# Moving one weight chunk's residual subtraction per expert pass from the Vector engine to GpSimd, with a new semaphore and adjusted counts

A Trainium2 kernel in raw Bass, reviewed for correctness before it was run.

## The reference

~~~python
import math
import jax, jax.numpy as jnp
from jax import lax
import numpy as np
D_MODEL = 1024
BATCH = 1
SEQ = 1024
DEPTH = 1
GRID_W = 64
CONV_W = 512
CONV_K = 3
N_HEADS = 8
HEAD_DIM = 64
ATTN_W = N_HEADS * HEAD_DIM
WIN_R = 8
WIN_C = 16
Q_ROWS = 8
Q_COLS = 16
K_COLS = 32
N_CBLK = GRID_W // Q_COLS
NEG_INF = -1e30
N_BRANCH = 2
PROJ_W = 3 * CONV_W + 3 * ATTN_W + N_BRANCH * D_MODEL
N_EXPERTS = 32
TOP_K = 4
D_EXPERT = D_MODEL
SWIGLU_ALPHA = 1.702
SWIGLU_LIMIT = 7.0
MOE_BLOCK = 128
NORM_EPS = 1e-6
kernel_name = "hybrid_shortconv_natten_moe_block"
def rms_norm(x, g):
    xf = x.astype(jnp.float32)
    y = xf * lax.rsqrt(jnp.mean(xf * xf, axis=-1, keepdims=True) + NORM_EPS)
    return (y * g.astype(jnp.float32)).astype(x.dtype)
def short_conv_mixer(x_in, b_gate, c_gate, conv_w):
    u = c_gate * x_in
    up = jnp.pad(u, ((0, 0), (1, 1), (0, 0)))
    conv = conv_w[0] * up[:, :-2] + conv_w[1] * up[:, 1:-1] + conv_w[2] * up[:, 2:]
    return b_gate * conv
def grid_layout(rows):
    wr = min(WIN_R, rows)
    qr = math.gcd(rows, Q_ROWS)
    kr = min(rows, qr + wr)
    n_rb = rows // qr
    rs = np.clip(np.arange(rows) - wr // 2, 0, rows - wr)
    cs = np.clip(np.arange(GRID_W) - WIN_C // 2, 0, GRID_W - WIN_C)
    q_rows = np.arange(rows).reshape(n_rb, qr)
    q_cols = np.arange(GRID_W).reshape(N_CBLK, Q_COLS)
    key_rows = np.clip(q_rows[:, 0] - wr // 2, 0, rows - kr)[:, None] + np.arange(kr)
    key_cols = np.clip(q_cols[:, 0] - WIN_C // 2, 0, GRID_W - K_COLS)[:, None] + np.arange(K_COLS)
    kr_b = key_rows[:, None, None, None, :, None]
    qr_b = q_rows[:, None, :, None, None, None]
    kc_b = key_cols[None, :, None, None, None, :]
    qc_b = q_cols[None, :, None, :, None, None]
    valid = ((kr_b >= rs[qr_b]) & (kr_b < rs[qr_b] + wr)
             & (kc_b >= cs[qc_b]) & (kc_b < cs[qc_b] + WIN_C))
    ridx = np.clip(kr_b - qr_b + WIN_R - 1, 0, 2 * WIN_R - 2)
    cidx = np.clip(kc_b - qc_b + WIN_C - 1, 0, 2 * WIN_C - 2)
    return qr, key_rows, key_cols, valid, ridx, cidx
def neighbourhood_attention(q, k, v, rpb):
    b, s, h, hd = q.shape
    rows = s // GRID_W
    qr, key_rows, key_cols, valid, ridx, cidx = grid_layout(rows)
    n_rb = rows // qr
    qg = q.reshape(b, n_rb, qr, N_CBLK, Q_COLS, h, hd)
    ridx_g = key_rows[:, :, None, None]
    cidx_g = key_cols[None, None, :, :]
    kg = k.reshape(b, rows, GRID_W, h, hd)[:, ridx_g, cidx_g]
    vg = v.reshape(b, rows, GRID_W, h, hd)[:, ridx_g, cidx_g]
    bias = jnp.where(jnp.asarray(valid), rpb[:, ridx, cidx].astype(jnp.float32), NEG_INF)
    scores = jnp.einsum('biajchd,bikjlhd->bhijackl', qg, kg,
                        preferred_element_type=jnp.float32) * (HEAD_DIM ** -0.5) + bias[None]
    probs = jax.nn.softmax(scores.reshape(*scores.shape[:-2], -1), axis=-1).reshape(scores.shape)
    out = jnp.einsum('bhijackl,bikjlhd->biajchd', probs.astype(v.dtype), vg)
    return out.reshape(b, s, h * hd)
def moe_ffn(h, w_router, b_router, w_gate, b_gate, w_up, b_up, w_down, b_down):
    b, s, d = h.shape
    n_tok = b * s
    n_asg = n_tok * TOP_K
    xt = h.reshape(n_tok, d)
    logits = jnp.dot(xt, w_router, preferred_element_type=jnp.float32) + b_router.astype(jnp.float32)
    top_v, top_i = lax.top_k(logits, TOP_K)
    gates = jax.nn.softmax(top_v, axis=-1)
    e_flat = top_i.reshape(n_asg).astype(jnp.int32)
    tok_flat = jnp.arange(n_asg, dtype=jnp.int32) // TOP_K
    order = jnp.argsort(e_flat)
    e_sorted = e_flat[order]
    tok_sorted = tok_flat[order]
    g_sorted = gates.reshape(n_asg)[order]
    counts = jnp.zeros((N_EXPERTS,), jnp.int32).at[e_flat].add(1)
    group_start = jnp.cumsum(counts) - counts
    padded = (counts + MOE_BLOCK - 1) // MOE_BLOCK * MOE_BLOCK
    padded_end = jnp.cumsum(padded)
    padded_start = padded_end - padded
    dest = padded_start[e_sorted] + jnp.arange(n_asg, dtype=jnp.int32) - group_start[e_sorted]
    n_blocks = -(-n_asg // MOE_BLOCK) + N_EXPERTS
    n_rows = n_blocks * MOE_BLOCK
    row_token = jnp.zeros((n_rows,), jnp.int32).at[dest].set(tok_sorted)
    row_gate = jnp.zeros((n_rows,), jnp.float32).at[dest].set(g_sorted)
    block_expert = jnp.minimum(
        jnp.searchsorted(padded_end, jnp.arange(n_blocks, dtype=jnp.int32) * MOE_BLOCK, side='right'),
        N_EXPERTS - 1).astype(jnp.int32)
    def expert_block(args):
        idx, gate, e = args
        xb = xt[idx]
        g = jnp.minimum(xb @ w_gate[e] + b_gate[e], SWIGLU_LIMIT)
        u = jnp.clip(xb @ w_up[e] + b_up[e], -SWIGLU_LIMIT, SWIGLU_LIMIT)
        act = g * jax.nn.sigmoid(SWIGLU_ALPHA * g) * (u + 1)
        y = act @ w_down[e] + b_down[e]
        return y * gate[:, None].astype(y.dtype)
    y_rows = lax.map(expert_block, (row_token.reshape(n_blocks, MOE_BLOCK),
                                    row_gate.reshape(n_blocks, MOE_BLOCK),
                                    block_expert)).reshape(n_rows, d)
    y = jax.ops.segment_sum(y_rows, row_token, num_segments=n_tok)
    return y.reshape(b, s, d).astype(h.dtype)
def setup_inputs(seed: int = 0) -> dict:
    key = jax.random.key(seed)
    ks = jax.random.split(key, 20)
    f32 = jnp.float32
    nrm = lambda k, shape, scale: jax.random.normal(k, shape, f32) * scale
    L, D, E, F = DEPTH, D_MODEL, N_EXPERTS, D_EXPERT
    return {
        'x': nrm(ks[0], (BATCH, SEQ, D), 1.0),
        'norm_mix': 1.0 + nrm(ks[1], (L, D), 0.01),
        'w_in': nrm(ks[2], (L, D, PROJ_W), D ** -0.5),
        'conv_w': nrm(ks[3], (L, CONV_K, CONV_W), CONV_K ** -0.5),
        'w_out_conv': nrm(ks[4], (L, CONV_W, D), CONV_W ** -0.5),
        'q_norm': 1.0 + nrm(ks[5], (L, HEAD_DIM), 0.01),
        'k_norm': 1.0 + nrm(ks[6], (L, HEAD_DIM), 0.01),
        'rpb': nrm(ks[7], (L, N_HEADS, 2 * WIN_R - 1, 2 * WIN_C - 1), 0.02),
        'w_out_attn': nrm(ks[8], (L, ATTN_W, D), ATTN_W ** -0.5),
        'w_o': nrm(ks[9], (L, D, D), D ** -0.5),
        'norm_ffn': 1.0 + nrm(ks[10], (L, D), 0.01),
        'w_router': nrm(ks[11], (L, D, E), D ** -0.5),
        'b_router': nrm(ks[12], (L, E), 0.01),
        'w_gate': nrm(ks[13], (L, E, D, F), D ** -0.5),
        'b_gate': nrm(ks[14], (L, E, F), 0.01),
        'w_up': nrm(ks[15], (L, E, D, F), D ** -0.5),
        'b_up': nrm(ks[16], (L, E, F), 0.01),
        'w_down': nrm(ks[17], (L, E, F, D), F ** -0.5),
        'b_down': nrm(ks[18], (L, E, D), 0.01),
    }
def reference(x, norm_mix, w_in, conv_w, w_out_conv, q_norm, k_norm, rpb, w_out_attn, w_o,
              norm_ffn, w_router, b_router, w_gate, b_gate, w_up, b_up, w_down, b_down):
    b, s, d = x.shape
    split_points = [CONV_W, 2 * CONV_W, 3 * CONV_W,
                    3 * CONV_W + ATTN_W, 3 * CONV_W + 2 * ATTN_W, 3 * CONV_W + 3 * ATTN_W,
                    3 * CONV_W + 3 * ATTN_W + D_MODEL]
    for l in range(DEPTH):
        h = rms_norm(x, norm_mix[l])
        proj = h @ w_in[l]
        x_in, b_g, c_g, q, k, v, gate_a, gate_b = jnp.split(proj, split_points, axis=-1)
        y_conv = short_conv_mixer(x_in, b_g, c_g, conv_w[l]) @ w_out_conv[l]
        q = rms_norm(q.reshape(b, s, N_HEADS, HEAD_DIM), q_norm[l])
        k = rms_norm(k.reshape(b, s, N_HEADS, HEAD_DIM), k_norm[l])
        v = v.reshape(b, s, N_HEADS, HEAD_DIM)
        y_attn = neighbourhood_attention(q, k, v, rpb[l]) @ w_out_attn[l]
        mixed = jax.nn.sigmoid(gate_a) * y_conv + jax.nn.sigmoid(gate_b) * y_attn
        x = x + mixed @ w_o[l]
        h = rms_norm(x, norm_ffn[l])
        x = x + moe_ffn(h, w_router[l], b_router[l], w_gate[l], b_gate[l],
                        w_up[l], b_up[l], w_down[l], b_down[l])
    return x
_drawn_inputs = setup_inputs
def setup_inputs(seed=0):
    import zlib
    import numpy as np
    out = dict(_drawn_inputs(seed))
    spreads = {}
    factors = {'q_norm': 7.264,
     'k_norm': 8.0,
     'rpb': 17.458,
     'b_gate': 8.0,
     'b_up': 21.606,
     'b_down': 8.0}
    for name, (base, spread) in spreads.items():
        noise = np.random.default_rng([zlib.crc32(name.encode()), seed]).standard_normal(out[name].shape)
        drawn = base * np.exp(spread * noise) if base else spread * noise
        out[name] = __import__('jax').numpy.asarray(drawn.astype(out[name].dtype))
    for name, factor in factors.items():
        out[name] = (out[name] * factor).astype(out[name].dtype)
    return out
~~~

## The kernel before

This version passed the check below.

Parts that the change does not touch are left out, as marked.

~~~python
from contextlib import ExitStack
import numpy as np
import concourse.bass as bass
from concourse import mybir
F32 = mybir.dt.float32
F32R = mybir.dt.float32r
BF16 = mybir.dt.bfloat16
I32 = mybir.dt.int32
U32 = mybir.dt.uint32
ALU = mybir.AluOpType
ACT = mybir.ActivationFunctionType
AX = mybir.AxisListType
P = 128
D = 1024
S = 1024
KT = D // P
TT = S // P
CONV = 512
HEADS, HD = 8, 64
GRID_W, ROWS = 64, S // 64
WIN_R, WIN_C = 8, 16
QR, QC = 8, 16
KR, KC = 12, 32
KEYS = KR * KC
ROW_BASE = [0, 4]
COL_BASE = [0, 8, 24, 32]
COL_VAR = [0, 1, 1, 2]
BIG = 1e30
E, TOPK = 32, 4
SLOTS = 160
PICKS = 2 * P
MAX_PASSES = E + S * TOPK // SLOTS
NT = MAX_PASSES + 4
DUMMY = S
ROWS_OUT = S + 2 * P
EPS = 1e-6
LIMIT, ALPHA = 7.0, 1.702
GU_CHUNKS = 8
D_CHUNKS = 4
PASS_CHUNKS = GU_CHUNKS + D_CHUNKS
CH = 2048
RING = 6
NSLOT = PASS_CHUNKS
SPLIT = 6
QD = 256
QT = 32
MSLOT = 4
WIN = 15 * 63 + 48
def layout(np_inputs):
# ... lines 50 to 57 left out
    return {
# ... lines 59 to 61 left out
        "qkgain": np.stack([np.tile(a["k_norm"][0], 2), np.tile(a["q_norm"][0], 2)], 1),
# ... lines 63 to 83 left out
def build(nc, A, out):
    ctx = ExitStack()
    with ctx:
        def sem(name):
            return ctx.enter_context(nc.semaphore(name))
        def sb(name, shape, dt=F32, where=ctx):
            return where.enter_context(nc.sbuf_tensor(name, shape, dt))
        psum = ctx.enter_context(nc.psum_tensor("psum", [P, 8 * 512], F32))
        bank = [psum[:, 512 * i:512 * i + 512] for i in range(8)]
        h2_rows = nc.dram_tensor("h2_rows", [ROWS_OUT, D], F32).ap()
        bias_parts = nc.dram_tensor("bias_parts", [3, 3, E, D], BF16).ap()
# ... lines 95 to 147 left out
        HALF = [slice(0, 512), slice(512, 1024)]
# ... lines 149 to 268 left out
        x_in = [sem(f"x_in{i}") for i in range(2)]
        w_in = [sem(f"w_in{i}") for i in range(MSLOT)]
        xsq = sem("xsq"); xvar = sem("xvar"); xrs = sem("xrs"); xnorm = sem("xnorm")
        xtr = sem("xtr"); xev = sem("xev")
        proj = sem("proj")
        qsq = sem("qsq"); qred = sem("qred"); qvar = sem("qvar"); qrs = sem("qrs"); qnorm = sem("qnorm"); qtr = sem("qtr"); qev = sem("qev")
        gain_ok = sem("gain_ok"); gain_in = sem("gain_in")
        vev = sem("vev"); v_moved = sem("v_moved")
        win_in = sem("win_in"); bias_ok = sem("bias_ok")
        sc = sem("sc"); smin = sem("smin"); sexp = sem("sexp"); sinv = sem("sinv"); snorm = sem("snorm")
        ptr = sem("ptr"); pev = sem("pev"); pvd = sem("pvd"); oev = sem("oev")
        uev = sem("uev"); cmul = sem("cmul"); cconv = sem("cconv"); bmul = sem("bmul")
        mtile = sem("mtile"); msig = sem("msig"); h_hi_ok = sem("h_hi_ok"); h_lo_ok = sem("h_lo_ok"); gate_hi_ok = sem("gate_hi_ok"); gate_lo_ok = sem("gate_lo_ok"); mmul = sem("mmul"); madd = sem("madd"); mhi = sem("mhi"); mixd = sem("mixd")
        yo_hi_ok = sem("yo_hi_ok"); yo_lo_ok = sem("yo_lo_ok"); merge_hi_ok = sem("merge_hi_ok"); merge_lo_ok = sem("merge_lo_ok"); wo_hi_ok = sem("wo_hi_ok"); wo_lo_ok = sem("wo_lo_ok")
        e_mm = sem("e_mm"); xe_in = [sem(f"xe_in{i}") for i in range(2)]; e_x1 = sem("e_x1"); e_sq = sem("e_sq"); e_var = sem("e_var"); e_rs = sem("e_rs")
        e_xn = sem("e_xn"); e_tr = sem("e_tr"); e_ht = sem("e_ht"); e_pt = sem("e_pt"); e_cp = sem("e_cp"); fold_ok = sem("fold_ok"); e_lg = sem("e_lg"); e_lc = sem("e_lc"); e_mx = sem("e_mx"); e_ix = sem("e_ix")
        x1_out = [sem(f"x1_out{i}") for i in range(2)]; h2_out = [sem(f"h2_out{i}") for i in range(2)]
        f_dve = sem("f_dve"); f_nm = sem("f_nm"); f_exp = sem("f_exp"); f_pe = sem("f_pe"); f_bf = sem("f_bf"); f_gate = sem("f_gate"); f_slot = sem("f_slot"); f_col = sem("f_col"); f_row = sem("f_row"); table_ok = sem("table_ok"); f_first = sem("f_first"); f_num = sem("f_num")
        bias_ld = sem("bias_ld"); bias_dv = sem("bias_dv"); bias_st = sem("bias_st"); rows_ok = sem("rows_ok")
        g_w = [sem(f"g_w{i}") for i in range(NSLOT)]
        first_lo = sem("first_lo")
        g_warm = sem("g_warm"); g_hi = sem("g_hi"); g_lo = sem("g_lo"); g_chunk = sem("g_chunk"); g_small = sem("g_small")
        g_bgu = sem("g_bgu"); g_bd = sem("g_bd")
        g_gu = sem("g_gu"); g_ev = sem("g_ev"); g_sig = sem("g_sig"); g_mul = sem("g_mul"); g_act = sem("g_act")
        g_atr = sem("g_atr"); g_ahi = sem("g_ahi"); g_alo = sem("g_alo"); g_d = sem("g_d"); g_y = sem("g_y")
        g_xtr = sem("g_xtr"); g_xhi = sem("g_xhi"); g_xlo = sem("g_xlo")
        g_base = sem("g_base"); g_col = sem("g_col"); g_pick = sem("g_pick"); g_imm = sem("g_imm"); g_ich = sem("g_ich"); g_rows = sem("g_rows")
        g_shift = sem("g_shift"); g_copy = sem("g_copy"); g_free = sem("g_free")
        g_gat = sem("g_gat"); g_gatb = sem("g_gatb"); g_sc = sem("g_sc"); g_scb = sem("g_scb")
        held = sem("held")
        items = []
        wk = A["w_in"].rearrange("(k p) n -> p k n", p=P)
        for c0 in (2560, 2048, 1536):
            for kh in range(2):
                items.append([(wk[:, 4 * kh:4 * kh + 4, c0:c0 + 512], 0, 4, 512)])
        for j in range(4):
            items.append([(wk[:, :, P * j:P * j + P], 0, 8, P), (wk[:, :, 1024 + P * j:1024 + P * j + P], 1024, 8, P)])
            items.append([(wk[:, :, 512 + P * j:512 + P * j + P], 0, 8, P)])
        woc = A["w_oc"].rearrange("(k p) n -> p k n", p=P)
        woa = A["w_oa"].rearrange("(k p) n -> p k n", p=P)
        for d in (*range(8), *range(8)):
            items.append([(wk[:, :, 3072 + P * d:3072 + P * d + P], 0, 8, P), (wk[:, :, 4096 + P * d:4096 + P * d + P], 1024, 8, P)])
            items.append([(woc[:, :, P * d:P * d + P], 0, 4, P), (woa[:, :, P * d:P * d + P], 512, 4, P)])
# ... lines 312 to 314 left out
        NI = len(items)
# ... lines 316 to 319 left out
        IT_CONV, IT_MERGE, IT_WO = 6, 14, 46
# ... lines 321 to 334 left out
        NCONST = 7
        pairs = HEADS // 2 * 8
        CSTEPS = 24 * KT
# ... lines 338 to 344 left out
        LAST_USE = [0, 2, 3, 4, 6, 7]
        def chunk_at(p, c0):
            return 12 * p + c0, c0 % NSLOT, c0 % SPLIT, p + c0 // NSLOT
        def raw_of(c0):
            slot = c0 % NSLOT
            return ring[:, slot, :] if slot < RING else late_raw[:, slot - RING, :]
        def lo_of(c0):
            slot = NSLOT - 1 if c0 == 0 else c0 % NSLOT
            return ring_lo[:, slot, :] if slot < RING else late_lo[:, slot - RING, :]
        def hold(e, s, value):
            e.wait_ge(s, value)
            e.sem_inc(held, 1)
        block = ctx.enter_context(nc.Block())
        @block.sync
        def _(e):
# ... lines 360 to 406 left out
            def load_gate_up(p, c0, k, ex):
                _, slot, _, _ = chunk_at(p, c0)
                for j, w in enumerate((wg, wu)):
                    src = w[:, bass.ds(ex, 1), k:k + 1, :].rearrange("p e k n -> p (e k n)")
                    e.dma_start(raw_of(c0)[:, D * j:D * j + D], src).then_inc(g_w[slot], 16)
            for t in range(TT):
                if t == 0:
# ... lines 414 to 430 left out
            def load_down(p, c0, c, ex):
                _, slot, _, _ = chunk_at(p, c0)
                for j in range(2):
                    src = wd[:, bass.ds(ex, 1), 2 * c + j:2 * c + j + 1, :].rearrange("p e k n -> p (e k n)")
                    e.dma_start(raw_of(c0)[:, D * j:D * j + D], src).then_inc(g_w[slot], 16)
            def load_bias_gu(ex):
                e.dma_start(brow_gu[0:3, :].rearrange("i (j n) -> i j n", j=2),
                            bias_parts[0:2, :, bass.ds(ex, 1), :].rearrange("j i e n -> i j (e n)")).then_inc(g_bgu, 16)
                for i in range(1, 4):
                    e.dma_start(brow_gu[QT * i:QT * i + 3, 512 * i:512 * i + 512],
                                bias_parts[i // 2, :, bass.ds(ex, 1), 512 * (i % 2):512 * (i % 2) + 512].rearrange("i e n -> i (e n)")).then_inc(g_bgu, 16)
            def load_bias_d(ex):
                e.dma_start(brow_d[0:3, :], bias_parts[2, :, bass.ds(ex, 1), :].rearrange("i e n -> i (e n)")).then_inc(g_bd, 16)
                e.dma_start(brow_d[QT:QT + 3, 512:D], bias_parts[2, :, bass.ds(ex, 1), 512:D].rearrange("i e n -> i (e n)")).then_inc(g_bd, 16)
            def room(p, c0):
                hold(e, g_chunk, 12 * p + (c0 - NSLOT + 1))
# ... lines 447 to 496 left out
        def _(e):
# ... lines 498 to 536 left out
            for hp in range(HEADS // 2):
# ... lines 538 to 542 left out
                for v in range(6):
                    rb, cv = v // 3, v % 3
                    r0, c0 = (4, 0)[rb], (16, 8, 0)[cv]
                    for i in range(2):
# ... lines 547 to 550 left out
                        e.tensor_tensor(bias[:, 2 * (v % 3) + i, :].rearrange("p (r c) -> p r c", r=KR),
                                        masks[:, v, :].rearrange("p (r c) -> p r c", r=KR),
                                        win[:, i, r0:r0 + KR, c0:c0 + KC], ALU.subtract).then_inc(bias_ok, 1)
            for t in range(TT):
                e.wait_ge(e_var, t + 1)
                e.tensor_tensor(rstd[:, t:t + 1], var[:, t:t + 1], half[:, 0:1], ALU.pow).then_inc(e_rs, 1)
            e.memset(ysb[:, :], 0.0).then_inc(made, 1)
            def first_rest(h):
                e.wait_ge(g_hi, 1)
                cols = slice(D * h, D * h + D)
                e.tensor_tensor(lo_of(0)[:, cols], raw_of(0)[:, cols], w_hi[:, 0, cols].bitcast(F32), ALU.subtract).then_inc(first_lo, 1)
            first_rest(0)
            e.wait_ge(f_slot, 1)
# ... lines 564 to 576 left out
            def gather(n, first):
                hold(e, g_rows, n + 1)
                if not first:
                    hold(e, g_xtr, n)
                e.indirect_dma_start(out=xg[:, :], out_offset=None, in_=h2_rows,
                                     in_offset=bass.IndirectOffsetOnAxis(ap=idx_new[:, 0:1], axis=0)).then_inc(g_gat, 16)
                e.indirect_dma_start(out=xgb[:, :], out_offset=None, in_=h2_quarters,
                                     in_offset=bass.IndirectOffsetOnAxis(ap=idx_new[:, 1:2], axis=0)).then_inc(g_gatb, 16)
            def scatter(n1):
                hold(e, g_y, 2 * n1 + 2)
                e.indirect_dma_start(out=out, out_offset=bass.IndirectOffsetOnAxis(ap=idx_cur[:, 0:1], axis=0),
                                     in_=ys[:, :], in_offset=None, compute_op=ALU.add).then_inc(g_sc, 16)
                e.indirect_dma_start(out=out_quarters, out_offset=bass.IndirectOffsetOnAxis(ap=idx_cur[:, 1:2], axis=0),
                                     in_=ysb[:, :], in_offset=None, compute_op=ALU.add).then_inc(g_scb, 16)
            def scattered(n):
                hold(e, g_sc, 16 * n)
                hold(e, g_scb, 16 * n)
            e.wait_ge(made, 10)
            gather(0, True)
            gather(1, False)
            pick_tokens(2, 4)
            e.wait_ge(table_ok, 1)
            n_loop = e.value_load(table[0:1, 2 * NT:2 * NT + 1], min_val=1, max_val=MAX_PASSES - 1)
            with e.Fori(0, n_loop) as p:
                gather(p + 2, False)
                with e.If(p > 0):
                    scatter(p)
                pick_tokens(p + 3)
                with e.If(p > 0):
                    scattered(p)
                e.sem_inc(g_free, 1)
            for i in range(2):
                scatter(n_loop + i)
                scattered(n_loop + i)
                e.sem_inc(g_free, 1)
            hold(e, g_y, 2 * n_loop + 5)
            e.indirect_dma_start(out=out_quarters, out_offset=bass.IndirectOffsetOnAxis(ap=idx_cur[:, 1:2], axis=0),
                                 in_=ysb[:, :], in_offset=None, compute_op=ALU.add).then_inc(g_scb, 16)
            hold(e, g_y, 2 * n_loop + 6)
            e.indirect_dma_start(out=out, out_offset=bass.IndirectOffsetOnAxis(ap=idx_cur[:, 0:1], axis=0),
                                 in_=ys[:, :], in_offset=None, compute_op=ALU.add).then_inc(g_sc, 16)
            scattered(n_loop + 2)
        @block.scalar
        def _(e):
            e.sem_inc(g_warm, 1)
            e.sem_inc(g_y, 2)
            def x_squares(t):
                e.wait_ge(x_in[t % 2], 16 * (t // 2 + 1))
                if t:
                    e.wait_ge(xsq, t)
# ... lines 627 to 786 left out
            def round_weights(p, c0, fresh):
                at, slot, hs, uses = chunk_at(p, c0)
                if not fresh:
                    e.wait_ge(g_chunk, at - SPLIT + 1)
                e.wait_ge(g_w[slot], 32 * uses + 32)
                e.activation(w_hi[:, hs, :], raw_of(c0), ACT.Copy).then_inc(g_hi, 1)
            def round_rows(n, hi, small, at, at_b):
                e.wait_ge(g_xtr, n + 1)
                e.activation(small[:, :, :].rearrange("p i t -> p (i t)"), bank[at_b][:, 0:PICKS], ACT.Copy)
                for i in range(2):
                    e.activation(hi[:, 4 * i:4 * i + 4, :], bank[at + i][:, :].rearrange("p (k t) -> p k t", k=4), ACT.Copy).then_inc(g_xhi, 1)
            def sigmoid(n, hb):
                hold(e, g_ev, 2 * n + 1)
                with e.If(hb > 0):
                    e.activation(stb[:, :], gtb[:, :], ACT.Sigmoid, scale=ALPHA)
                e.activation(st[:, :], gt[:, :], ACT.Sigmoid, scale=ALPHA).then_inc(g_sig, 1)
            def act_rows(n, hb, at, at_b, hi=aT_hi, small=aTb):
                hold(e, g_atr, n + 1)
                with e.If(hb > 0):
                    e.activation(small[:, :, :].rearrange("p i t -> p (i t)"), bank[at_b][:, 0:PICKS], ACT.Copy)
                for i in range(2):
                    e.activation(hi[:, 4 * i:4 * i + 4, :], bank[at + i][:, :].rearrange("p (k t) -> p k t", k=4), ACT.Copy).then_inc(g_ahi, 1)
            def y_out(n1, hb):
                e.wait_ge(g_free, n1 + 1)
                e.wait_ge(g_shift, n1 + 1)
                e.wait_ge(g_d, n1 + 1)
                e.activation(ys[:, 0:512], bank[4][:, :], ACT.Copy, scale=gate_cur[:, 0:1]).then_inc(g_y, 1)
                with e.If(hb > 0):
                    e.activation(ysb[:, :], bank[7][:, 0:QD], ACT.Copy, scale=gate_cur[:, 1:2])
                e.wait_ge(g_chunk, 12 * n1 + 8)
                e.activation(ys[:, 512:D], bank[5][:, :], ACT.Copy, scale=gate_cur[:, 0:1]).then_inc(g_y, 1)
            copy_logits(TT - 1)
# ... lines 819 to 837 left out
            with e.Fori(0, n_loop) as p:
                e.wait_ge(g_warm, 1 + p)
                e.activation(warm[:, :], half[:, 0:1], ACT.Sigmoid).then_inc(g_warm, 1)
                hb = e.value_load(table[0:1, bass.ds(p + NT, 1)], min_val=0, max_val=1)
                hbn = e.value_load(table[0:1, bass.ds(p + (NT + 1), 1)], min_val=0, max_val=1)
# ... lines 843 to 885 left out
        def _(e):
# ... lines 887 to 902 left out
            def row_terms():
# ... lines 904 to 920 left out
                e.tensor_scalar(row_step[:, 0:1], row_base[:, 0:1], -1.0, None, ALU.mult).then_inc(rows_ok, 1)
                e.tensor_tensor(row_step[:, 1:2], quarter[:, 3:4], row_base[:, 1:2], ALU.subtract).then_inc(rows_ok, 1)
            def moe_bias(i):
                if i == 0:
                    e.wait_ge(bias_ld, 48)
                    e.tensor_copy(bias_bf[0], bias_in).then_inc(bias_dv, 1)
                elif i < 4:
                    e.wait_ge(bias_dv, 2 * i - 1)
                    e.tensor_tensor(bias_rest, bias_in if i == 1 else bias_rest, bias_bf[i - 1], ALU.subtract).then_inc(bias_dv, 1)
                    e.wait_ge(bias_dv, 2 * i)
                    e.tensor_copy(bias_bf[i], bias_rest).then_inc(bias_dv, 1)
            def rest_of_front(it):
                e.wait_ge(front_hi_ok, it + 1)
                e.tensor_tensor(front_lo(it), ring[:, it % MSLOT, :], front_hi(it).bitcast(F32), ALU.subtract).then_inc(front_lo_ok, 1)
            def rest_of_tile(n):
                t, (hi, lo) = n % TT, front_tile(n)
                e.wait_ge(tile_hi, n)
                e.tensor_tensor(lo, hT[:, :, P * t:P * t + P], hi.bitcast(F32), ALU.subtract).then_inc(tile_lo, 1)
            x_evac(0)
            rest_of_front(0)
# ... lines 941 to 1043 left out
            def rest_of_gate_weights(n):
                e.wait_ge(gate_hi_ok, n + 1)
                s = (IT_MERGE + 2 * n) % MSLOT
                e.tensor_tensor(ring_lo[:, s, :], ring[:, s, :], gate_hi[:, n % 2, :].bitcast(F32), ALU.subtract).then_inc(gate_lo_ok, 1)
            def rest_of_merge_weights(n):
                e.wait_ge(merge_hi_ok, n + 1)
                s = (IT_MERGE + 2 * n + 1) % MSLOT
                e.tensor_tensor(ring_lo[:, s, 0:D], ring[:, s, 0:D], merge_hi[:, :].bitcast(F32), ALU.subtract).then_inc(merge_lo_ok, 1)
            def rest_of_rows_in(hf):
                if hf == 0:
                    e.wait_ge(proj, 3 * TT + 23)
                for k in range(KT):
                    e.wait_ge(h_hi_ok, 8 * hf + k + 1)
                    e.tensor_tensor(h_lo[hf][:, k, :], hT[:, k, HALF[hf]], h_hi[hf][:, k, :].bitcast(F32), ALU.subtract).then_inc(h_lo_ok, 1)
            def rest_of_branches(hf):
                for k in range(KT):
                    e.wait_ge(yo_hi_ok, 8 * hf + k + 1)
                    branch = (ypre, oT)[k // 4]
                    e.tensor_tensor(yo_lo[hf][:, k, :], branch[:, k % 4, HALF[hf]], yo_hi[hf][:, k, :].bitcast(F32), ALU.subtract).then_inc(yo_lo_ok, 1)
            def rest_of_out_weights(j):
                e.wait_ge(wo_hi_ok, j + 1)
                s = (IT_WO + j) % MSLOT
                if j < 2:
                    e.tensor_tensor(ring_lo[:, s, :], ring[:, s, :], gate_hi[:, j, :].bitcast(F32), ALU.subtract).then_inc(wo_lo_ok, 1)
                else:
                    e.tensor_tensor(ring_lo[:, s, :].rearrange("p (a n) -> p a n", a=4), ring[:, s, :].rearrange("p (a n) -> p a n", a=4),
                                    wo_hi_late[:, 4 * j - 8:4 * j - 4, :].bitcast(F32), ALU.subtract).then_inc(wo_lo_ok, 1)
            rest_of_gate_weights(0)
            rest_of_rows_in(0)
# ... lines 1073 to 1075 left out
            for n in range(16):
# ... lines 1077 to 1092 left out
                e.wait_ge(mhi, n + 1)
                e.tensor_tensor(mixed_lo[hf][:, d, :], tmp[2], mixed_hi[:, d, HALF[hf]].bitcast(F32), ALU.subtract).then_inc(mixd, 1)
                if n == 7:
                    rest_of_branches(1)
# ... lines 1097 to 1192 left out
            def row_numbers(n, at):
# ... lines 1194 to 1208 left out
                e.sem_inc(g_ich, 1)
            def rest_of_weights(p, c0):
                at, slot, hs, _ = chunk_at(p, c0)
                e.wait_ge(g_hi, at + 1)
                e.tensor_tensor(lo_of(c0), raw_of(c0), w_hi[:, hs, :].bitcast(F32), ALU.subtract).then_inc(g_lo, 1)
            def small_taken(b, groups):
                with e.If(b > 0):
                    hold(e, g_small, groups)
            def rest_of_rows(n, hi, lo, at):
                e.wait_ge(g_xhi, 2 * n + 2)
                for i in range(2):
                    e.tensor_tensor(lo[:, 4 * i:4 * i + 4, :], bank[at + i][:, :].rearrange("p (k t) -> p k t", k=4),
                                    hi[:, 4 * i:4 * i + 4, :].bitcast(F32), ALU.subtract).then_inc(g_xlo, 1)
            def slots_of(n, ex):
                e.tensor_scalar(base[:, :], base[:, :], float(-SLOTS), None, ALU.add).then_inc(g_base, 1)
                e.wait_ge(g_pick, TT * n)
                e.wait_ge(g_base, n)
                e.tensor_scalar(slot_col[:, :, :], slot_of[:, :, bass.ds(ex, 1)], base[:, 0:1], None, ALU.add).then_inc(g_col, 1)
            def evacuate(n, hb, chunks):
                hold(e, g_gu, n + 1)
                with e.If(hb > 0):
                    e.tensor_scalar(gtb[:, :], bank[6][:, 0:QD], LIMIT, None, ALU.min)
                    e.tensor_scalar(utb[:, :], bank[6][:, QD:2 * QD], LIMIT, -LIMIT, ALU.min, ALU.max)
                e.tensor_scalar(gt[:, :], psum[:, 0:D], LIMIT, None, ALU.min).then_inc(g_ev, 1)
                e.wait_ge(g_chunk, chunks)
                e.tensor_scalar(ut[:, :], psum[:, D:2 * D], LIMIT, -LIMIT, ALU.min, ALU.max).then_inc(g_ev, 1)
            def swiglu(n, hb):
                hold(e, g_sig, n + 1)
                with e.If(hb > 0):
# ... lines 1238 to 1243 left out
            def rest_of_act(n, at, hi=aT_hi, lo=aT_lo):
                e.wait_ge(g_ahi, 2 * n + 2)
                for i in range(2):
                    e.tensor_tensor(lo[:, 4 * i:4 * i + 4, :], bank[at + i][:, :].rearrange("p (k t) -> p k t", k=4),
                                    hi[:, 4 * i:4 * i + 4, :].bitcast(F32), ALU.subtract).then_inc(g_alo, 1)
            def shift_rows(n, last):
                e.wait_ge(g_free, n + 2)
# ... lines 1251 to 1331 left out
            for k in range(5, GU_CHUNKS):
                rest_of_weights(0, k)
            n_loop = e.value_load(table[0:1, 2 * NT:2 * NT + 1], min_val=1, max_val=MAX_PASSES - 1)
            hb1 = e.value_load(table[0:1, NT + 1:NT + 2], min_val=0, max_val=1)
            with e.If(hb1 < 1):
                rest_of_weights(0, 8)
            rest_of_rows(1, xT_hi, xT_lo, 4)
            evacuate(0, hb0, GU_CHUNKS)
            with e.If(hb1 > 0):
                hold(e, g_small, 3)
                rest_of_weights(0, 8)
            row_numbers(2, 7)
            with e.Fori(0, n_loop) as p:
                hb = e.value_load(table[0:1, bass.ds(p + NT, 1)], min_val=0, max_val=1)
                hbn = e.value_load(table[0:1, bass.ds(p + (NT + 1), 1)], min_val=0, max_val=1)
                hb2 = e.value_load(table[0:1, bass.ds(p + (NT + 2), 1)], min_val=0, max_val=1)
                exn = e.value_load(table[0:1, bass.ds(p + 3, 1)], min_val=0, max_val=E - 1)
                slots_of(p + 3, exn)
                for k in range(1, 4):
                    rest_of_weights(p, 8 + k)
                swiglu(p, hb)
                small_taken(hbn, 3 * p + 4)
                rest_of_weights(p, 8 + 4)
                for k in range(5, 7):
                    rest_of_weights(p, 8 + k)
                rest_of_act(p, 4)
                for k in range(7, GU_CHUNKS):
                    rest_of_weights(p, 8 + k)
                small_taken(hb, 3 * p + 5)
                for c in range(2):
                    rest_of_weights(p, 16 + c)
                evacuate(p + 1, hbn, 12 * p + 16)
                for c in range(2, 4):
                    rest_of_weights(p, 16 + c)
                rest_of_rows(p + 2, xT_hi, xT_lo, 0)
                shift_rows(p, False)
                small_taken(hb2, 3 * p + 6)
                rest_of_weights(p, 12 + 8)
                row_numbers(p + 3, 3)
            hbm = e.value_load(table[0:1, bass.ds(n_loop + NT, 1)], min_val=0, max_val=1)
            hbe = e.value_load(table[0:1, bass.ds(n_loop + (NT + 1), 1)], min_val=0, max_val=1)
            for k in range(1, 4):
                rest_of_weights(n_loop, 8 + k)
            swiglu(n_loop, hbm)
            small_taken(hbe, 3 * n_loop + 4)
            for k in range(4, 7):
                rest_of_weights(n_loop, 8 + k)
            rest_of_act(n_loop, 4)
            rest_of_weights(n_loop, 8 + 7)
            small_taken(hbm, 3 * n_loop + 5)
            for c in range(2):
                rest_of_weights(n_loop, 16 + c)
            evacuate(n_loop + 1, hbe, 12 * n_loop + 16)
            rest_of_weights(n_loop, 16 + 2)
            swiglu(n_loop + 1, hbe)
            rest_of_weights(n_loop, 16 + 3)
            shift_rows(n_loop, False)
            rest_of_act(n_loop + 1, 0, xT_hi, xT_lo)
            small_taken(hbe, 3 * n_loop + 6)
            for c in range(4, 8):
                rest_of_weights(n_loop, 16 + c)
            shift_rows(n_loop + 1, True)
        @block.tensor
        def _(e):
# ... lines 1396 to 1676 left out
            def small_down(p, c0, b, rows, dst, small=aTb):
                with e.If(b > 0):
                    landed_chunks(p, range(c0, c0 + D_CHUNKS))
                    hold(e, g_ahi, rows)
                    for k in range(KT):
                        off = D * (k % 2)
                        for j in range(4):
                            e.matmul(dst[QT * j:QT * j + QT, 0:QD], small[:, k % 2, QT * (k // 2):QT * (k // 2) + QT],
                                     raw_of(c0 + k // 2)[:, off + QD * j:off + QD * j + QD], start=(k == 0), stop=False)
            def gate_up(p, c0, k, hi=xT_hi, lo=xT_lo, halves=False, aside=None, signals_small=False, numbers=None):
                at, _, hs, _ = chunk_at(p, c0)
                e.wait_ge(g_hi, at + 1)
                for i in range(3):
                    if halves and i == 2:
# ... lines 1691 to 1697 left out
                e.matmul(bank[3][:, :], lo[:, k, :], w_hi[:, hs, 1536:2048], start=False, stop=False)
                if aside:
                    aside()
                if hi is aT_hi and k == 0:
                    e.wait_ge(first_lo, 2)
                e.wait_ge(g_lo, at + 1)
                for i in range(4):
                    ins = e.matmul(bank[i][:, :], hi[:, k, :], lo_of(c0)[:, 512 * i:512 * i + 512], start=False, stop=(k == KT - 1))
                    if signals_small and i == 0:
                        ins.then_inc(g_small, 1)
                    if k == KT - 1 and i == 1:
                        ins.then_inc(g_gu, 1)
                ins.then_inc(g_chunk, 1)
            def gate_up_bias(n, b, ends=True):
                hold(e, g_bgu, 64 * n + 64)
                with e.If(b > 0):
                    for j in range(4):
                        e.matmul(bank[6][QT * j:QT * j + QT, :].rearrange("p (g n) -> p g n", g=2), ones_bf[0:3, 0:QT],
                                 gu_bias[:, :, QD * j:QD * j + QD], start=False, stop=ends)
                for i in range(4):
                    e.matmul(bank[i][:, :], ones_bf[QT * i:QT * i + 3, :], brow_gu[QT * i:QT * i + 3, 512 * i:512 * i + 512], start=False, stop=False)
            def act_transpose(n, hb, at, at_b):
                e.wait_ge(g_act, n + 1)
                hold(e, g_y, 2 * n + 2)
                with e.If(hb > 0):
                    for i in range(2):
                        e.transpose(bank[at_b][:, P * i:P * i + P], utb[:, P * i:P * i + P], ident[:, :])
                for k in range(KT):
                    ins = e.transpose(bank[at + k // 4][:, P * (k % 4):P * (k % 4) + P], ut[:, P * k:P * k + P], ident[:, :])
                ins.then_inc(g_atr, 1)
            def down(p, c0, c, aside=None, signals_small=False):
                at, slot, hs, _ = chunk_at(p, c0)
                e.wait_ge(g_hi, at + 1)
                halves = [(k, h, D * (k % 2) + 512 * h) for k in (2 * c, 2 * c + 1) for h in range(2)]
                for k, h, at0 in halves:
                    e.matmul(bank[4 + h][:, :], aT_hi[:, k, :], w_hi[:, hs, at0:at0 + 512], start=(k == 0), stop=False)
                for k, h, at0 in halves:
                    e.matmul(bank[4 + h][:, :], aT_lo[:, k, :], w_hi[:, hs, at0:at0 + 512], start=False, stop=False)
                if aside:
                    aside()
                e.wait_ge(g_lo, at + 1)
                for n, (k, h, at0) in enumerate(sorted(halves, key=lambda part: part[1])):
                    last = k == KT - 1
                    ins = e.matmul(bank[4 + h][:, :], aT_hi[:, k, :], lo_of(c0)[:, at0:at0 + 512], start=False, stop=last)
                    if signals_small and n == 0:
                        ins.then_inc(g_small, 1)
                    if last and h == 0:
                        ins.then_inc(g_d, 1)
                ins.then_inc(g_chunk, 1)
            def down_bias(n, b):
                hold(e, g_bd, 32 * n + 32)
                with e.If(b > 0):
                    for j in range(4):
                        e.matmul(bank[7][QT * j:QT * j + QT, 0:QD], ones_bf[0:3, 0:QT], brow_d[0:3, QD * j:QD * j + QD], start=False, stop=True)
                for h in range(2):
                    e.matmul(bank[4 + h][:, :], ones_bf[QT * h:QT * h + 3, :], brow_d[QT * h:QT * h + 3, 512 * h:512 * h + 512], start=False, stop=False)
            e.wait_ge(f_first, 1)
            hb0 = e.value_load(first_b[0:1, 0:1], min_val=0, max_val=1)
            rows_transpose(0, 4, 7)
            e.wait_ge(f_gate, TT // 2)
            first_sums(3, bank[6][:, 8:14]).then_inc(g_imm, 1)
            def first_small_and_bias():
                e.wait_ge(g_copy, 1)
# ... lines 1761 to 1764 left out
            for k in range(GU_CHUNKS):
                if k % 4 == 0:
                    e.wait_ge(g_xlo, 1 + k // 4)
                gate_up(0, k, k, aT_hi, aT_lo, aside=first_small_and_bias if k == 0 else second_small if k == 3 else None, signals_small=k in (0, 3))
                if k == 0:
                    ex1 = e.value_load(table[0:1, 1:2], min_val=0, max_val=E - 1)
# ... lines 1771 to 1778 left out
            small_gate_up(0, 8, range(4), hb1, 3, evacuated=1)
            slot_rows(2, ex2, 7, opens=g_small).then_inc(g_imm, 1)
            with e.Fori(0, n_loop) as p:
                e.wait_ge(g_ev, 2 * p + 1)
                e.wait_ge(g_xlo, 2 * p + 4)
                flags = {}
                def load_flags():
                    flags["hbn"] = e.value_load(table[0:1, bass.ds(p + (NT + 1), 1)], min_val=0, max_val=1)
                    flags["hb"] = e.value_load(table[0:1, bass.ds(p + NT, 1)], min_val=0, max_val=1)
                    flags["hb2"] = e.value_load(table[0:1, bass.ds(p + (NT + 2), 1)], min_val=0, max_val=1)
                def third_expert():
                    flags["ex3"] = e.value_load(table[0:1, bass.ds(p + 3, 1)], min_val=0, max_val=E - 1)
                gate_up(p, 8, 0, halves=True, aside=load_flags, numbers=p + 3)
                hbn, hb, hb2 = flags["hbn"], flags["hb"], flags["hb2"]
                def second_rows():
                    small_gate_up(p, 12, range(4, KT), hbn, 2 * p + 3)
                def down_rows():
                    small_down(p, 16, hb, 2 * p + 1, bank[7])
                def next_rows():
                    small_gate_up(p, 20, range(4), hb2, 2 * p + 5)
                for k in range(1, GU_CHUNKS):
                    gate_up(p, 8 + k, k, aside={1: second_rows, 5: down_rows}.get(k), signals_small=k in (1, 5))
                    if k == 3:
                        act_transpose(p, hb, 4, 7)
                        gate_up_bias(p + 1, hbn)
                e.wait_ge(g_alo, 2 * p + 2)
                for c in range(D_CHUNKS):
                    down(p, 16 + c, c, aside={1: third_expert, 2: next_rows}.get(c), signals_small=c == 2)
                    if c == 0:
                        rows_transpose(p + 2, 0, 2)
                    if c == 2:
                        slot_rows(p + 3, flags["ex3"], 3).then_inc(g_imm, 1)
                        down_bias(p, hb)
            hbm = e.value_load(table[0:1, bass.ds(n_loop + NT, 1)], min_val=0, max_val=1)
            hbe = e.value_load(table[0:1, bass.ds(n_loop + (NT + 1), 1)], min_val=0, max_val=1)
            def last_act_transpose():
                hold(e, g_act, n_loop + 2)
                with e.If(hbe > 0):
                    for i in range(2):
                        e.transpose(bank[2][:, P * i:P * i + P], utb[:, P * i:P * i + P], ident[:, :])
                for k in range(KT):
                    ins = e.transpose(bank[k // 4][:, P * (k % 4):P * (k % 4) + P], ut[:, P * k:P * k + P], ident[:, :])
                ins.then_inc(g_atr, 1)
            def last_down():
                def part(c, h):
                    at, slot, hs, _ = chunk_at(n_loop, 20 + c)
                    if h == 0:
                        e.wait_ge(g_lo, at + 1)
                    for k in (2 * c, 2 * c + 1):
                        at0 = D * (k % 2) + 512 * h
                        product(bank[3 + 3 * h][:, :], xT_hi[:, k, :], xT_lo[:, k, :], w_hi[:, hs, at0:at0 + 512], lo_of(20 + c)[:, at0:at0 + 512], k == 0, False)
                def bias(h):
                    e.matmul(bank[3 + 3 * h][:, :], ones_bf[QT * h:QT * h + 3, :], brow_d[QT * h:QT * h + 3, 512 * h:512 * h + 512], start=False, stop=True).then_inc(g_d, 1)
# ... lines 1832 to 1866 left out
_INPUTS = ["x", "nmix", "w_in", "convw", "w_oc", "qkgain", "windows", "w_oa", "w_o", "nffn", "nffnc", "w_r", "b_r",
           "w_gate", "b_gate", "w_up", "b_up", "w_down", "b_down"]
def kernel(**inputs):
# ... lines 1870 to 1875 left out
    aps = {n: nc.dram_tensor(f"in_{n}", arrays[n].shape, mybir.dt.from_np(arrays[n].dtype), kind="ExternalInput").ap()
           for n in _INPUTS + ["masks"]}
    out = nc.dram_tensor("out_rows", [ROWS_OUT, D], F32, kind="ExternalOutput").ap()
# ... lines 1879 to 1882 left out
~~~

## The change

Each expert pass splits every weight chunk into a rounded high part on the Scalar engine and a residual on the Vector engine, so the Vector engine carries a dozen large subtractions per trip. The change gives the residual of the last down-projection chunk (`lo_of(19)`) to GpSimd, which has spare time between `pick_tokens` and `scattered`. GpSimd signals through the new `g_lo_pool`, which `down` waits on through `of_pool`. The Vector engine adds one to `g_lo` with `sem_inc`, so all later thresholds of the form `at + 1` stay as they were.

~~~diff
--- before.py
+++ after.py
@@ -286,9 +286,9 @@
         f_dve = sem("f_dve"); f_nm = sem("f_nm"); f_exp = sem("f_exp"); f_pe = sem("f_pe"); f_bf = sem("f_bf"); f_gate = sem("f_gate"); f_slot = sem("f_slot"); f_col = sem("f_col"); f_row = sem("f_row"); table_ok = sem("table_ok"); f_first = sem("f_first"); f_num = sem("f_num")
         bias_ld = sem("bias_ld"); bias_dv = sem("bias_dv"); bias_st = sem("bias_st"); rows_ok = sem("rows_ok")
         g_w = [sem(f"g_w{i}") for i in range(NSLOT)]
         first_lo = sem("first_lo")
-        g_warm = sem("g_warm"); g_hi = sem("g_hi"); g_lo = sem("g_lo"); g_chunk = sem("g_chunk"); g_small = sem("g_small")
+        g_warm = sem("g_warm"); g_hi = sem("g_hi"); g_lo = sem("g_lo"); g_chunk = sem("g_chunk"); g_small = sem("g_small"); g_lo_pool = sem("g_lo_pool")
         g_bgu = sem("g_bgu"); g_bd = sem("g_bd")
         g_gu = sem("g_gu"); g_ev = sem("g_ev"); g_sig = sem("g_sig"); g_mul = sem("g_mul"); g_act = sem("g_act")
         g_atr = sem("g_atr"); g_ahi = sem("g_ahi"); g_alo = sem("g_alo"); g_d = sem("g_d"); g_y = sem("g_y")
         g_xtr = sem("g_xtr"); g_xhi = sem("g_xhi"); g_xlo = sem("g_xlo")
@@ -601,8 +601,13 @@
                 gather(p + 2, False)
                 with e.If(p > 0):
                     scatter(p)
                 pick_tokens(p + 3)
+                hold(e, g_hi, 12 * p + 20)
+                hb = e.value_load(table[0:1, bass.ds(p + NT, 1)], min_val=0, max_val=1)
+                with e.If(hb > 0):
+                    hold(e, g_small, 3 * p + 5)
+                e.tensor_tensor(lo_of(19), raw_of(19), w_hi[:, 19 % SPLIT, :].bitcast(F32), ALU.subtract).then_inc(g_lo_pool, 1)
                 with e.If(p > 0):
                     scattered(p)
                 e.sem_inc(g_free, 1)
             for i in range(2):
@@ -1360,10 +1365,10 @@
                 small_taken(hb, 3 * p + 5)
                 for c in range(2):
                     rest_of_weights(p, 16 + c)
                 evacuate(p + 1, hbn, 12 * p + 16)
-                for c in range(2, 4):
-                    rest_of_weights(p, 16 + c)
+                rest_of_weights(p, 16 + 2)
+                e.sem_inc(g_lo, 1)
                 rest_of_rows(p + 2, xT_hi, xT_lo, 0)
                 shift_rows(p, False)
                 small_taken(hb2, 3 * p + 6)
                 rest_of_weights(p, 12 + 8)
@@ -1724,9 +1729,9 @@
                         e.transpose(bank[at_b][:, P * i:P * i + P], utb[:, P * i:P * i + P], ident[:, :])
                 for k in range(KT):
                     ins = e.transpose(bank[at + k // 4][:, P * (k % 4):P * (k % 4) + P], ut[:, P * k:P * k + P], ident[:, :])
                 ins.then_inc(g_atr, 1)
-            def down(p, c0, c, aside=None, signals_small=False):
+            def down(p, c0, c, aside=None, signals_small=False, of_pool=None):
                 at, slot, hs, _ = chunk_at(p, c0)
                 e.wait_ge(g_hi, at + 1)
                 halves = [(k, h, D * (k % 2) + 512 * h) for k in (2 * c, 2 * c + 1) for h in range(2)]
                 for k, h, at0 in halves:
@@ -1735,8 +1740,10 @@
                     e.matmul(bank[4 + h][:, :], aT_lo[:, k, :], w_hi[:, hs, at0:at0 + 512], start=False, stop=False)
                 if aside:
                     aside()
                 e.wait_ge(g_lo, at + 1)
+                if of_pool is not None:
+                    e.wait_ge(g_lo_pool, of_pool)
                 for n, (k, h, at0) in enumerate(sorted(halves, key=lambda part: part[1])):
                     last = k == KT - 1
                     ins = e.matmul(bank[4 + h][:, :], aT_hi[:, k, :], lo_of(c0)[:, at0:at0 + 512], start=False, stop=last)
                     if signals_small and n == 0:
@@ -1802,9 +1809,9 @@
                         act_transpose(p, hb, 4, 7)
                         gate_up_bias(p + 1, hbn)
                 e.wait_ge(g_alo, 2 * p + 2)
                 for c in range(D_CHUNKS):
-                    down(p, 16 + c, c, aside={1: third_expert, 2: next_rows}.get(c), signals_small=c == 2)
+                    down(p, 16 + c, c, aside={1: third_expert, 2: next_rows}.get(c), signals_small=c == 2, of_pool=p + 1 if c == 3 else None)
                     if c == 0:
                         rows_transpose(p + 2, 0, 2)
                     if c == 2:
                         slot_rows(p + 3, flags["ex3"], 3).then_inc(g_imm, 1)
~~~

## The check

The check is the build for the chip, then a run in the instruction-level simulator with its race detector on. The run must end, and the outputs must be finite and agree with the reference within bounds. The ways it can end:

A. it passes
B. a data race: two accesses to the same memory (SBUF, PSUM or DRAM) that nothing orders, a PSUM bank conflict among them
C. a semaphore race: a wait that different increments can meet, or an increment or clear that is not ordered with a wait and can change what the wait sees
D. deadlock or hang: instructions wait on each other for ever, whether the build finds the cycle, the simulator stops, or the run times out
E. NaN or inf turns up in an output or on the way
F. wrong values: finite, but they differ from the reference by more than the check allows
G. a read of memory that was never written or still holds another tile's data, or an access out of bounds
H. the build refuses the kernel: no space, an operand or instruction that the hardware rules do not allow, or a check of the builder such as low-precision accumulation
I. the chip stops the program with an error

## The review, before the run

**`g_lo`, the count that changed hands.** Before, every increment of `g_lo` in the loop rode on a subtraction: `e.tensor_tensor(lo_of(c0), ...).then_inc(g_lo, 1)`. Those complete in order, so `g_lo >= at + 1` proved that chunk `at` was ready. Now the Vector engine runs `rest_of_weights(p, 16 + 2)` and then a bare `e.sem_inc(g_lo, 1)`, with no wait between them.

The Trainium skill, in "PSUM — Partial Sum Buffer", states that the sequencer runs semaphore operations itself. It waits only for earlier engine instructions to be dispatched, so such an increment is no completion signal.

Trip 0 in numbers:
- After chunk 17, `g_lo` is 18.
- Chunk 18's subtraction covers 2048 fp32 elements, about 2.3 µs in 1× mode. It should bring 19, and the bare increment should bring 20.
- If the bare increment lands while the subtraction is in flight, it brings 19 itself.
- In `down(0, 18, 2)` the tensor engine executes `e.wait_ge(g_lo, at + 1)` with `at = 18`, so it waits for 19. Either increment can satisfy that wait.
- `c == 2` has no `of_pool`, so nothing else protects `lo_of(18)`. The tensor engine may read it half written.

The same holds at 12p+19 on every trip. Chunk 19 itself is protected, because it also waits on `g_lo_pool`.

Other bare increments are weaker precedents. `held` is never waited on in the code shown. `g_free` follows DMA waits when `p > 0`, and the code shown only ever increments it with `sem_inc`. `sem_inc(g_y, 2)` comes before every producer. The body of `row_numbers`, which ends with `e.sem_inc(g_ich, 1)`, is not shown.

**GpSimd operands, safe.** `hold(e, g_hi, 12 * p + 20)` means chunk 12p+19 has been rounded. The rounding had waited on `g_w[7]`, so the raw load is ordered as well.

**Reuse of slot 7, safe.** The earlier occupant is chunk 12p+7. Rounding chunk 12p+19 waits for `g_chunk >= 12p+14`, so the tensor engine has finished with that occupant. The next load waits on `g_chunk` for chunk 12p+19, which follows `g_lo_pool >= p + 1`.

**`w_hi` half 1, safe.** Chunk 12p+25 overwrites it only after `g_chunk >= 12p+20`.

**Small products on raw weights, safe.** `small_down` runs inside chunk 12p+13. That chunk brings `g_small` to 3p+5, and GpSimd holds on this value under the same `hb` flag. `table` is loaded after `table_ok`.

**`g_lo_pool` count, safe.** There is one increment per trip and the wait is `p + 1`. The tail keeps chunk 19 on the Vector engine in `rest_of_weights(n_loop, 16 + 3)`.

**Deadlock, none found.** GpSimd now waits for the rounding of chunk 12p+19 before it increments `g_free`. That rounding needs the tensor engine through chunk 12p+13. The Vector work for those chunks precedes `shift_rows(p)`, the consumer of `g_free`. `gather(p + 2)` and `scatter(p)` are issued before the new wait. `y_out(p)` depends on the previous GpSimd trip, whose rounding precedes it.

**Build and numerics, safe.** GpSimd touches only SBUF here. `first_rest` already issues this subtraction with the same operand types on the same engine. One more semaphore leaves the count under the 256 on the core, of which some are reserved. The arithmetic is unchanged.

**Least trusted place:** `e.sem_inc(g_lo, 1)` directly after the subtraction of chunk 18. It passes only if the simulator treats that increment as ordered behind the preceding Vector instruction. The code elsewhere waits on its own engine's completions, for example `g_warm` before rewriting `warm`. This suggests the detector does not take same-engine program order as completion. A check of the semaphore would report ambiguous increments; a check of memory alone would report a race on `lo_of(18)`.

A 30%, B 13%, C 47%, D 4%, E 1%, F 3%, G 1%, H 1%, I 0%.

Forecast: C.

## The result

The version failed with a semaphore race.

~~~text
SemaphoreRace: DVE (I-4336) increments semaphore 216:g_lo from 19 to 20 and is not ordered after PE (I-8954)'s wait for it >= 17, which can be met by DVE (I-4314) (incremented it to 17) and also by this update: on hardware the wait may pass after either.
~~~

## The repair

A later version passed the same check. Against the failing version:

~~~diff
--- before.py
+++ after.py
@@ -1361,19 +1361,18 @@
                     rest_of_weights(p, 8 + k)
                 rest_of_act(p, 4)
                 for k in range(7, GU_CHUNKS):
                     rest_of_weights(p, 8 + k)
                 small_taken(hb, 3 * p + 5)
                 for c in range(2):
                     rest_of_weights(p, 16 + c)
                 evacuate(p + 1, hbn, 12 * p + 16)
                 rest_of_weights(p, 16 + 2)
-                e.sem_inc(g_lo, 1)
                 rest_of_rows(p + 2, xT_hi, xT_lo, 0)
                 shift_rows(p, False)
                 small_taken(hb2, 3 * p + 6)
                 rest_of_weights(p, 12 + 8)
                 row_numbers(p + 3, 3)
             hbm = e.value_load(table[0:1, bass.ds(n_loop + NT, 1)], min_val=0, max_val=1)
             hbe = e.value_load(table[0:1, bass.ds(n_loop + (NT + 1), 1)], min_val=0, max_val=1)
             for k in range(1, 4):
                 rest_of_weights(n_loop, 8 + k)
@@ -1699,19 +1698,19 @@
                     e.matmul(bank[i][:, :], lo[:, k, :], w_hi[:, hs, 512 * i:512 * i + 512], start=False, stop=False)
                 if numbers is not None:
                     e.wait_ge(g_rows, numbers)
                 e.matmul(bank[3][:, :], hi[:, k, :], w_hi[:, hs, 1536:2048], start=(k == 0), stop=False)
                 e.matmul(bank[3][:, :], lo[:, k, :], w_hi[:, hs, 1536:2048], start=False, stop=False)
                 if aside:
                     aside()
                 if hi is aT_hi and k == 0:
                     e.wait_ge(first_lo, 2)
-                e.wait_ge(g_lo, at + 1)
+                e.wait_ge(g_lo, 11 * p + (c0 + 1))
                 for i in range(4):
                     ins = e.matmul(bank[i][:, :], hi[:, k, :], lo_of(c0)[:, 512 * i:512 * i + 512], start=False, stop=(k == KT - 1))
                     if signals_small and i == 0:
                         ins.then_inc(g_small, 1)
                     if k == KT - 1 and i == 1:
                         ins.then_inc(g_gu, 1)
                 ins.then_inc(g_chunk, 1)
             def gate_up_bias(n, b, ends=True):
                 hold(e, g_bgu, 64 * n + 64)
@@ -1734,21 +1733,22 @@
                 at, slot, hs, _ = chunk_at(p, c0)
                 e.wait_ge(g_hi, at + 1)
                 halves = [(k, h, D * (k % 2) + 512 * h) for k in (2 * c, 2 * c + 1) for h in range(2)]
                 for k, h, at0 in halves:
                     e.matmul(bank[4 + h][:, :], aT_hi[:, k, :], w_hi[:, hs, at0:at0 + 512], start=(k == 0), stop=False)
                 for k, h, at0 in halves:
                     e.matmul(bank[4 + h][:, :], aT_lo[:, k, :], w_hi[:, hs, at0:at0 + 512], start=False, stop=False)
                 if aside:
                     aside()
-                e.wait_ge(g_lo, at + 1)
                 if of_pool is not None:
                     e.wait_ge(g_lo_pool, of_pool)
+                else:
+                    e.wait_ge(g_lo, 11 * p + (c0 + 1))
                 for n, (k, h, at0) in enumerate(sorted(halves, key=lambda part: part[1])):
                     last = k == KT - 1
                     ins = e.matmul(bank[4 + h][:, :], aT_hi[:, k, :], lo_of(c0)[:, at0:at0 + 512], start=False, stop=last)
                     if signals_small and n == 0:
                         ins.then_inc(g_small, 1)
                     if last and h == 0:
                         ins.then_inc(g_d, 1)
                 ins.then_inc(g_chunk, 1)
             def down_bias(n, b):
@@ -1824,19 +1824,19 @@
                     for i in range(2):
                         e.transpose(bank[2][:, P * i:P * i + P], utb[:, P * i:P * i + P], ident[:, :])
                 for k in range(KT):
                     ins = e.transpose(bank[k // 4][:, P * (k % 4):P * (k % 4) + P], ut[:, P * k:P * k + P], ident[:, :])
                 ins.then_inc(g_atr, 1)
             def last_down():
                 def part(c, h):
                     at, slot, hs, _ = chunk_at(n_loop, 20 + c)
                     if h == 0:
-                        e.wait_ge(g_lo, at + 1)
+                        e.wait_ge(g_lo, 11 * n_loop + (21 + c))
                     for k in (2 * c, 2 * c + 1):
                         at0 = D * (k % 2) + 512 * h
                         product(bank[3 + 3 * h][:, :], xT_hi[:, k, :], xT_lo[:, k, :], w_hi[:, hs, at0:at0 + 512], lo_of(20 + c)[:, at0:at0 + 512], k == 0, False)
                 def bias(h):
                     e.matmul(bank[3 + 3 * h][:, :], ones_bf[QT * h:QT * h + 3, :], brow_d[QT * h:QT * h + 3, 512 * h:512 * h + 512], start=False, stop=True).then_inc(g_d, 1)
                 for c in range(2):
                     part(c, 0)
                     part(c, 1)
                 part(2, 0)
~~~

## Which parts matter

Each of these was run through the same check:

- only the part of the repair at lines 1370 to 1370 (from `e.sem_inc(g_lo, 1)`) of the failing version: deadlocked ("DeadlockException: Deadlock detected! / simulate(): machine quiescent with 15 timeline(s) still parked — deadlock: /   core 0 I-1088: parked on SemWait { wait: SyncWait { sync_type: semaphore, id: 240, ant_name: Some("g_rows"), wait_mode: sem_ge_reg, wait_value: None, wait_reg: Some("Pool_tmp_1085") }, receive_overhead_ns: 8 }")
- the repair without its part at lines 1708 to 1708 (from `e.wait_ge(g_lo, at + 1)`) of the failing version: deadlocked ("DeadlockException: Deadlock detected! / simulate(): machine quiescent with 13 timeline(s) still parked — deadlock: /   core 0 I-1132: parked on SemWait { wait: SyncWait { sync_type: semaphore, id: 215, ant_name: Some("g_hi"), wait_mode: sem_ge_reg, wait_value: None, wait_reg: Some("Pool_tmp_1129") }, receive_overhead_ns: 8 }")
- the repair without its part at lines 1743 to 1746 (from `e.wait_ge(g_lo, at + 1)`) of the failing version: deadlocked ("DeadlockException: Deadlock detected! / simulate(): machine quiescent with 15 timeline(s) still parked — deadlock: /   core 0 I-1088: parked on SemWait { wait: SyncWait { sync_type: semaphore, id: 240, ant_name: Some("g_rows"), wait_mode: sem_ge_reg, wait_value: None, wait_reg: Some("Pool_tmp_1085") }, receive_overhead_ns: 8 }")
- the repair without its part at lines 1833 to 1833 (from `e.wait_ge(g_lo, at + 1)`) of the failing version: deadlocked ("DeadlockException: Deadlock detected! / simulate(): machine quiescent with 29 timeline(s) still parked — deadlock: /   core 0 I-1215: parked on SemWait { wait: SyncWait { sync_type: semaphore, id: 231, ant_name: Some("g_y"), wait_mode: sem_ge_reg, wait_value: None, wait_reg: Some("Pool_tmp_1212") }, receive_overhead_ns: 8 }")
- only the part of the repair at lines 1708 to 1708 (from `e.wait_ge(g_lo, at + 1)`) of the failing version: failed with a semaphore race, as before
- only the part of the repair at lines 1743 to 1746 (from `e.wait_ge(g_lo, at + 1)`) of the failing version: failed with a semaphore race, as before

## Why

The fault is the pair the change put in the Vector engine's loop: `rest_of_weights(p, 16 + 2)` followed at once by `e.sem_inc(g_lo, 1)`. Every other loop increment of `g_lo` shown rides on a subtraction through `.then_inc(g_lo, 1)` and arrives when that subtraction completes. The bare increment belongs to no subtraction.

**Count for trip 0.**
- Before the loop `g_lo` reaches 9, for chunks 0 to 8. Part of that code is left out; the old waits of `at + 1` imply it.
- Chunks 9 to 15 bring it to 16, chunk 16 brings 17, chunk 17 brings 18 and chunk 18 brings 19. The bare increment makes 20.
- This matches the message: the wait for 17 is `down(0, 16, 0)` with `at = 16`, I-4314 is chunk 16's subtraction, and the step from 19 to 20 is most plausibly the `sem_inc`. The message does not name the source line.

**Why a wait for 17 is affected.** Between chunk 16's subtraction and the bare increment, the Vector program waits only on other engines: `g_hi`, `g_gu` and `g_chunk` (16 in trip 0). None of these shows that the subtractions of chunks 16, 17 or 18 have finished. `g_chunk >= 16` says only that the tensor engine finished chunk 15, just before its wait for 17. So the increment is ordered neither behind those completions nor behind the wait, and it can be the one that makes 17. With four attached increments, as before the change, the order was fixed and the check passed.

**What the repair does.** Deleting `e.sem_inc(g_lo, 1)` removes the race. This is a cure: each remaining `g_lo` increment in the loop again marks a completed subtraction, and chunk 19 rests on `g_lo_pool`, which is attached to GpSimd's subtraction. Changing only the `gate_up` wait, or only the `down` waits, left the race in place.

The other three hunks leave the wait for 17 in trip 0 as it was (p is 0), so they do not touch the race that the tool named, but they are required once the increment is gone. A trip now makes 11 increments: chunks 9 to 18, and chunk 20, which is chunk 8 of the next trip. Chunk `c0` is therefore ready at 11p + c0 + 1. An unchanged wait of 12p + c0 + 1 asks for p increments too many.
- Deletion alone deadlocked.
- The repair without its `gate_up`, `down` or `last_down` hunk deadlocked in each case.

For `last_down` the arithmetic is closed. The total is 9 + 11·n_loop + 15 = 11·n_loop + 24. The old wait for its last chunk is 12·n_loop + 24, and n_loop is at least 1, so it can never be met.

In `down`, chunk 19 inside the loop now waits for its residual on `g_lo_pool` alone. A `g_lo` wait of 11p + 20 there would ask for chunk 20's subtraction. In the tail the Vector engine still makes chunk 19, so the `else` branch is right there, provided the omitted calls pass no `of_pool`.

**Not settled.** The trip in which the loop variants deadlock is not settled. The whole repair with the bare increment kept was not run. The move of the subtraction to GpSimd is not at fault, since the repaired version keeps it and passes.

## On a chip

It could do harm on a chip. The Trainium skill, in "PSUM — Partial Sum Buffer", says that a semaphore operation run by the sequencer waits only for earlier engine instructions to be dispatched, so the tensor engine could pass a `g_lo` wait one increment early and multiply by a residual that is stale or half written. How often that would happen, or how large the error would be, no run shows.

## The review in hindsight

The forecast of C was right. The deciding step was to separate the kinds of increment: "Now the Vector engine runs `rest_of_weights(p, 16 + 2)` and then a bare `e.sem_inc(g_lo, 1)`, with no wait between them." It then asked which wait either increment could meet.

There is one real flaw, in the numbers. "After chunk 17, `g_lo` is 18" treats the subtractions of chunks 16 and 17 as complete when the bare increment runs. The review therefore named only the wait for 19, in `down(0, 18, 2)`, with its counterpart at 12p+19 in each trip, and only `lo_of(18)` as exposed. The tool named the wait for 17, in `down(0, 16, 0)`.

The rule the review had just stated covers those two subtractions as well. Reading back from the `sem_inc`, the waits in `rest_of_weights` and `evacuate` are on `g_hi`, `g_gu` and `g_chunk`; none is on `g_lo`. The exposed range therefore starts at chunk 16 at the latest.

## What to carry to other kernels

When a piece of work moves to another engine, do not keep the old counter in step with a bare increment behind increments attached to instructions, unless a wait or an explicit drain comes first that shows those complete: the bare one does not itself wait for the earlier ones to complete. Read backwards from it to the newest instruction of its own engine that the waits or explicit drains before it show complete, directly or through another engine, because counts made after that instruction may be met early; a wait such as `g_chunk >= 16` here stands behind chunk 17's subtraction and yet shows only chunk 15's complete. If the increment is dropped instead, recount the increments per trip and change every wait that uses the old multiple, those after the loop included; leaving out any one of the three hunks that do so here ended in a deadlock.
